# A change to a kernel

A Trainium2 kernel in raw Bass. Each change is traced through the code before it is run; then its result is given, and at the end why.

## The inputs

From the reference program:

~~~python
D_MODEL = 1024
BATCH = 1
SEQ = 512
DEPTH = 1
CTX_LEN = 256
GRID_W = 64
EPS = 1e-6
N_ATTN_HEADS = 8
ATTN_DH = 64
ATTN_DV = 2 * ATTN_DH
ATTN_QK_DIM = N_ATTN_HEADS * 2 * ATTN_DH
ATTN_V_DIM = N_ATTN_HEADS * ATTN_DV
ATTN_SCALE = ATTN_DH ** -0.5
ATTN_QBLOCK = 128
ROPE_THETA = 10000.0
ROPE_AXIS_DIM = ATTN_DH // 2
D_SSD = D_MODEL
SSD_HEADDIM = 64
SSD_HEADS = D_SSD // SSD_HEADDIM
SSD_GROUPS = 4
SSD_HPG = SSD_HEADS // SSD_GROUPS
SSD_STATE = 128
SSD_CONV_W = 3
SSD_CHUNK = 64
XBC_DIM = D_SSD + 2 * SSD_GROUPS * SSD_STATE
IN_SPLITS = (ATTN_QK_DIM, 2 * ATTN_QK_DIM, 2 * ATTN_QK_DIM + ATTN_V_DIM, 2 * ATTN_QK_DIM + ATTN_V_DIM + D_SSD, 2 * ATTN_QK_DIM + ATTN_V_DIM + D_SSD + XBC_DIM, 2 * ATTN_QK_DIM + ATTN_V_DIM + D_SSD + XBC_DIM + 2 * SSD_HEADS)
IN_COLS = IN_SPLITS[-1] + 2 * D_MODEL
N_EXPERTS = 64
EXPERT_FF = 256
SHARED_FF = 256
TOP_K = 8
N_EXPERT_GROUPS = 8
TOPK_GROUPS = 4
ROUTED_SCALE = 2.5
MOE_BLOCK = 128
DEPTH_2 = 2
HEAD_DIM = 64
def setup_inputs(seed=0):
    out = dict(first_inputs(seed))
    for name, value in second_inputs(seed + 1).items():
        if name != "x":
            out[name + "_2"] = value
    return out
def setup_inputs(seed=0):
    import zlib
    import numpy as np
    out = dict(_drawn_inputs(seed))
    spreads = {}
    factors = {'lam_k2': 2.92, 'd_skip': 2.817, 'conv_b_2': 4.95}
    for name, (base, spread) in spreads.items():
        noise = np.random.default_rng([zlib.crc32(name.encode()), seed]).standard_normal(out[name].shape)
        drawn = base * np.exp(spread * noise) if base else spread * noise
        out[name] = jnp.asarray(drawn.astype(out[name].dtype))
    for name, factor in factors.items():
        out[name] = (out[name] * factor).astype(out[name].dtype)
    return out
~~~

## The kernel

This version passes the check below. Parts that the changes do not touch are left out, as marked.

~~~python
import itertools
import numpy as np
import concourse.bass as bass
from concourse import mybir
from contextlib import ExitStack
F32 = mybir.dt.float32
ACT = mybir.ActivationFunctionType
ALU = mybir.AluOpType
AX = mybir.AxisListType.X
P = 128
D = 1024
KD = D // P
SEQ = 512
NT = SEQ // P
CTX = 256
NC = CTX // P
# ... lines 17 to 23 left out
        self.sem, self.n = sem, 0
# ... lines 25 to 35 left out
class Chip:
# ... lines 37 to 40 left out
        self.placed = {}
# ... lines 42 to 48 left out
        self.ring = Ring(self.sb(ctx, "weights", [P, SLOTS, KD * GW]),
                         [self.sem(f"weights_landed{i}") for i in range(SLOTS)], self.sem("weights_used"))
# ... lines 51 to 53 left out
        self.split = SplitRing(self)
# ... lines 55 to 57 left out
    def sb(self, ctx, name, shape, dt=F32):
        self.uid += 1
        start = (self.nc.sbuf_base + 31) // 32 * 32
        tensor = ctx.enter_context(self.nc.sbuf_tensor(f"{name}_{self.uid}", shape, dt))
        self.placed[id(tensor)] = (tensor, name, start, shape)
        return tensor
    def rounded(self, tensor):
        _, name, start, shape = self.placed[id(tensor)]
        self.uid += 1
        return self.nc.alloc_sbuf_tensor_at(f"{name}_r_{self.uid}", shape, F32R, offset=start)
    def over(self, tensor, name, shape, dt, skip=0):
        _, _, start, _ = self.placed[id(tensor)]
        self.uid += 1
        tensor = self.nc.alloc_sbuf_tensor_at(f"{name}_o_{self.uid}", shape, dt, offset=start + 4 * skip)
        self.placed[id(tensor)] = (tensor, name, start + 4 * skip, shape)
        return tensor
    def sem(self, name):
        self.uid += 1
        s = self.nc.alloc_semaphore(f"{name}_{self.uid}")
        self.sems.append(s)
        return s
# ... lines 79 to 93 left out
        for at, k, w, src in parts:
# ... lines 95 to 114 left out
class SplitRing:
# ... lines 116 to 143 left out
        for i, pair in enumerate(pairs):
# ... lines 145 to 163 left out
    def pair(self, n):
        return self.borrowed[n][0] if n in self.borrowed else self.parts[n % 2]
    def high_ahead(self, c, act):
        if self.lent is None:
            self.buffers(c, None)
        self.high(c, act)
        self.high_made = True
    def low_ahead(self, c, dve):
        self.low(c, dve)
        self.low_made = True
# ... lines 174 to 214 left out
        block = s.enter_context(nc.Block())
        @block.scalar
        def _(act):
            for high, _, values in pairs:
                nc.scalar.activation(high, values, ACT.Copy).then_inc(rounded, 1)
        @block.vector
        def _(dve):
            for n, (high, low, values) in enumerate(pairs):
                dve.wait_ge(rounded, n + 1)
                nc.vector.tensor_tensor(low, values, high.bitcast(F32), ALU.subtract)
# ... lines 225 to 230 left out
        c.split.owed = 0
# ... lines 232 to 253 left out
        block = s.enter_context(nc.Block())
        if ahead:
            @block.sync
            def _(sp):
                c.split.ahead(sp, ahead)
        @block.scalar
        def _(act):
            for t in range(nt):
                act.wait_ge(turned, 2 * t + 2)
                for k in range(4, nk):
                    last = nc.scalar.activation(dst(k, t), turned_block(c, t, k, None), ACT.Copy, scale=gain(k) if gain else 1.0)
                last.then_inc(taken_a, 1)
        @block.vector
        def _(dve):
            for t in range(nt):
                dve.wait_ge(turned, 2 * t + 1)
                for k in range(4):
                    if gain:
                        last = nc.vector.tensor_scalar(dst(k, t), turned_block(c, t, k, None), gain(k), None, ALU.mult)
                    else:
                        last = nc.vector.tensor_copy(dst(k, t), turned_block(c, t, k, None))
                last.then_inc(taken_v, 1)
        @block.tensor
        def _(pe):
            for t in range(nt):
                if t >= 2:
                    pe.wait_ge(taken_v, t - 1)
                    pe.wait_ge(taken_a, t - 1)
                for k in range(nk):
                    b = 2 * (t % 2) + k // 4
                    last = nc.tensor.transpose(c.ps[:, b, (k % 4) * P:(k % 4 + 1) * P], src(t)[:, k * P:(k + 1) * P],
                                               c.ident[:])
                    if k in (3, nk - 1):
                        last.then_inc(turned, 1)
# ... lines 288 to 291 left out
DH = 64
FF = 2816
KF = FF // P
FT = 256
def dilated_attention(c, triples, pair, tiles):
    nc = c.nc
    J = len(triples)
    with ExitStack() as s:
# ... lines 300 to 317 left out
        block = s.enter_context(nc.Block())
# ... lines 319 to 327 left out
        def _(sp):
            c.split.ahead(sp, tiles)
# ... lines 330 to 358 left out
        def _(act):
            for i in range(J + 4):
                if i < J:
                    act.wait_ge(biased, i + 1)
                    nc.scalar.activation(pr[:, i % 3], pr[:, i % 3], ACT.Exp, bias=nm[:, i % 3:i % 3 + 1],
                                         scale=DH ** -0.5, accum_out=total[:, i % 3:i % 3 + 1]).then_inc(expd, 1)
# ... lines 365 to 426 left out
        block = s.enter_context(nc.Block())
        @block.sync
        def _(sp):
            if first:
                first(sp)
            if tables:
                tables[0](sp)
            c.split.load(sp, [tile for tile, _ in jobs])
            if late:
                late(sp)
            if ahead:
                c.split.ahead(sp, ahead)
        if pool_work:
            @block.gpsimd
            def _(pool):
                pool_work(pool, roped, left)
# ... lines 443 to 538 left out
        at = slice(t, t + 1)
# ... lines 540 to 543 left out
class Turn:
    def __init__(self, c, row, xg, rs, rooted, banks, high, low):
        self.row, self.xg, self.rs, self.rooted, self.banks, self.high, self.low = row, xg, rs, rooted, banks, high, low
        self.weighted, self.turned = c.sem("turn_weighted"), c.sem("turn_turned")
        self.highs, self.lows = c.sem("turn_high"), c.sem("turn_low")
    def weigh(self, c, dve, t):
        if t >= 2:
            dve.wait_ge(self.turned, 2 * (t - 1))
        if self.rooted:
            dve.wait_ge(self.rooted, t + 1)
        c.nc.vector.scalar_tensor_tensor(self.xg[:, t % 2], c.x[:, t], self.rs[:, t:t + 1], self.row, ALU.mult, ALU.mult).then_inc(self.weighted, 1)
# ... lines 555 to 591 left out
        at = slice(t, t + 1)
# ... lines 593 to 605 left out
        self.c, self.res, self.rows, self.turn = c, res, rows, turn
    def act(self, act):
        c, res, rows, turn = self.c, self.res, self.rows, self.turn
# ... lines 609 to 625 left out
        c, res, rows = self.c, self.res, self.rows
# ... lines 627 to 664 left out
        c, res, rows, turn = self.c, self.res, self.rows, self.turn
# ... lines 666 to 681 left out
        c, res, rows = self.c, self.res, self.rows
# ... lines 683 to 717 left out
class TurnPlain(Turn):
    def weigh(self, c, dve, t):
        if t >= 2:
            dve.wait_ge(self.turned, 2 * (t - 1))
        dve.wait_ge(self.rooted, t + 1)
        c.nc.vector.tensor_scalar(self.xg[:, t % 2], c.x[:, t], self.rs[:, t:t + 1], None, ALU.mult).then_inc(self.weighted, 1)
    def block(self, c, k, t):
        return c.hT[:, k, t * P:(t + 1) * P], c.ps[:, self.banks(t, k // 4), (k % 4) * P:(k % 4 + 1) * P]
    def out_v(self, c, dve, t):
        dve.wait_ge(self.turned, 2 * t + 1)
        for k in range(4):
            to, frm = self.block(c, k, t)
            c.nc.vector.tensor_scalar(to, frm, c.scale2[:, k:k + 1], c.shift2[:, k:k + 1], ALU.mult, ALU.add)
    def out_a(self, c, act, t):
        act.wait_ge(self.turned, 2 * t + 2)
        for k in range(4, KD):
            to, frm = self.block(c, k, t)
# ... lines 735 to 737 left out
        c, res, rows, turn = self.c, self.res, self.rows, self.turn
# ... lines 739 to 767 left out
def final_product(c, pe, res, place, n):
    weights = []
# ... lines 770 to 784 left out
def project_norm(c, w, groups, lhs, gain, scratch, rows_of, ahead, begun, rows_late=None):
# ... lines 786 to 788 left out
        rows, turn = rows_of(s, scratch[1])
        tail = TailBegun(c, res, rows, turn, begun)
        block = s.enter_context(nc.Block())
        @block.sync
        def _(sp):
            if rows_late:
                rows_late[0](sp)
            c.split.load(sp, group_tiles(w, groups))
            c.split.ahead(sp, ahead, begun.pairs)
        @block.tensor
        def _(pe):
            for i, (g, n) in enumerate(groups[:-1]):
                for hf in range(2):
                    high, low = group_weights(c, pe, n)
                    for t in range(NT):
                        tok = slice(t * P, (t + 1) * P)
                        for j in range(n):
                            mm3(c, c.ps[:, 2 * t + hf], (lhs[0][:, g + j, tok], lhs[1][:, g + j, tok]), (high[:, j], low[:, j]),
                                i == 0 and j == 0, False)
            g, n = groups[-1]
            tail.pe(pe, final_product(c, pe, res, [x[:, g:g + n] for x in lhs], n))
        @block.scalar
        def _(act):
            for i in range(2 * len(groups) + len(begun.pairs)):
                c.split.high(c, act)
            tail.act(act)
        @block.gpsimd
        def _(pool):
            tail.pool(pool)
        @block.vector
        def _(dve):
            for i in range(2 * len(groups) + len(begun.pairs)):
                c.split.low(c, dve)
            if rows_late:
                dve.wait_ge(rows_late[1], rows_late[2])
            tail.dve(dve)
# ... lines 825 to 827 left out
def ffn(c, l, big, src, gain, next_rows, ahead, early, store, opened, following):
    nc, t = c.nc, c.t
    w_up, w_down = t["w_up_2"][l], t["w_down_2"][l]
    with ExitStack() as s:
# ... lines 832 to 858 left out
        block = s.enter_context(nc.Block())
# ... lines 860 to 864 left out
        def _(sp):
            sp.dma_start(columns[:], t["taps_2"][l]).then_inc(taps, 16)
            c.split.load(sp, up_tiles(w_up))
            if early:
                early(sp)
            c.split.load(sp, group_tiles(w_down, DOWN))
            if ahead:
                c.split.ahead(sp, ahead, following.pairs)
            if store:
                for tile in range(NT):
                    sp.wait_ge(res.added, tile + 1)
                    sp.dma_start(store[tile], c.x[:, tile]).then_inc(stored, 16)
                sp.wait_ge(stored, 16 * NT)
# ... lines 878 to 912 left out
        def _(act):
            def lhs_part(i):
# ... lines 915 to 920 left out
                nc.scalar.activation(parts_of(i)[0], gT[:, first:first + n], ACT.Copy).then_inc(lhs_high, 1)
            c.split.high(c, act)
            for f in range(KF + 1):
# ... lines 924 to 927 left out
                if f < KF:
                    for v in range(2):
# ... lines 930 to 932 left out
                        ch = v * KF + f
                        nc.scalar.activation(a[:, f % 2, v], c.ps[:, 2 * (f % 4) + v], ACT.Identity, scale=conv[:, 2, ch:ch + 1],
                                             bias=bias[:, ch:ch + 1]).then_inc(begun, 1)
# ... lines 936 to 954 left out
        def _(pool):
            if next_rows:
                tail.pool(pool)
            else:
                for tile in range(NT):
                    res.root(c, pool, tile)
        @block.vector
        def _(dve):
# ... lines 963 to 968 left out
            for f in range(KF + 1):
                if f >= ready:
                    c.split.low(c, dve)
                if f < KF:
                    for v in range(2):
                        ch = v * KF + f
# ... lines 975 to 977 left out
                    for v in range(2):
                        ch = v * KF + f
# ... lines 980 to 1000 left out
class TurnBeside:
    AFTER = (3, 5, 6, 7)
    BEFORE = {0: ((0, 1), ()), 4: ((2,), (0,)), 6: ((3,), (1,)), 7: ((), (2,))}
# ... lines 1004 to 1016 left out
    def dve(self, dve, i, left):
        weighs, lows = self.BEFORE.get(i, ((), ()))
# ... lines 1019 to 1024 left out
class ForgetBeside:
# ... lines 1026 to 1032 left out
    def sp(self, sp):
        t, fx = self.t, self.fx
        sp.dma_start(fx.tri[:, 0], t["tri"][0]).then_inc(self.landed, 16)
        sp.dma_start(fx.tri[:, 1], t["tri"][4]).then_inc(self.landed, 16)
        sp.dma_start(fx.tri[:, 2], t["causal"]).then_inc(self.landed, 16)
        sp.dma_start(self.bf[:], t["b_f_2"].unsqueeze(0).to_broadcast([P, B_HEADS])).then_inc(self.landed, 16)
# ... lines 1039 to 1053 left out
    def act(self, act, i):
        c, fx = self.c, self.fx
        if i == 3:
            act.wait_ge(self.ready, 1)
            c.nc.scalar.activation(fx.e, fx.e, ACT.Exp, scale=-1.0).then_inc(self.ready, 1)
            act.wait_ge(self.ready, 2)
            c.nc.scalar.activation(fx.e, fx.e, ACT.Ln, bias=1.0).then_inc(self.ready, 1)
        if i == 6:
            act.wait_ge(self.summed, 1)
            c.nc.scalar.activation(fx.chigh[:], c.ps[0:3 * B_HEADS, 4], ACT.Copy).then_inc(self.parted, 1)
# ... lines 1064 to 1100 left out
        self.tri = c.over(rows, "triangles", [P, 3, P], F32, D + SEQ)
        self.prepared, self.cleared = c.sem("fox_prepared"), c.sem("fox_cleared")
    def more(self, c):
        at = c.split.highs % 2
# ... lines 1105 to 1132 left out
def fox(c, t, room):
    nc = c.nc
    U = B_HEADS * NT
# ... lines 1136 to 1139 left out
    with ExitStack() as s:
# ... lines 1141 to 1151 left out
        block = s.enter_context(nc.Block())
# ... lines 1153 to 1155 left out
        def _(sp):
            c.split.ahead(sp, group_tiles(t["w_o_b_2"][0], [(0, 4), (4, 4)]))
        @block.gpsimd
        def _(pool):
            room.clear(c, pool, 1)
            pool.wait_ge(room.cleared, 2)
            room.prepare(c, pool, 1)
            for f in range(2, KD):
                pool.wait_ge(scored, 8 * (f - 1))
                room.prepare(c, pool, f)
# ... lines 1166 to 1203 left out
        def _(act):
            for n in range(U + 6):
# ... lines 1206 to 1212 left out
                if 0 <= n - 3 < U:
# ... lines 1214 to 1218 left out
                    nc.scalar.activation(pT[:, NT * (h % 2):NT * (h % 2) + i + 1, i * P:(i + 1) * P],
                                         c.ps[:, 4 + j % 2, 0:(i + 1) * P].rearrange("p (b n) -> p b n", n=P), ACT.Copy).then_inc(copied, 1)
                j = n - 6
                if j >= 0 and j % 8 == 7:
                    f = j // 8
                    act.wait_ge(headed, 2 * f + 2)
                    nc.scalar.activation(oT[0][:, f], c.ps[:, 6 + f % 2], ACT.Copy).then_inc(highed, 1)
# ... lines 1226 to 1250 left out
def block2(c, out, y_dram, acc):
    nc, t = c.nc, c.t
    gains = t["norm_gains_2"]
    def row(sp, dst, src, landed):
        sp.dma_start(dst, src.to_broadcast([P, D])).then_inc(landed, 16)
# ... lines 1256 to 1259 left out
    with ExitStack() as s2:
        kept = [c.over(acc, f"weight_part{i}", [P, PART], F32R, i * PART) for i in range(2)]
        kept += [c.sb(s2, f"weight_part{i}", [P, PART], F32R) for i in range(2, 4)]
        c.split.kept = kept if c.split.highs % 2 else kept[2:4] + kept[0:2]
        rows = c.sb(s2, "norm_rows", [P, 2, D])
# ... lines 1265 to 1285 left out
        with ExitStack() as s:
            plain = c.sb(s, "oT_parts", [P, 2, KA, SEQ])
            rounded = c.rounded(plain)
            pair = [rounded[:, x] for x in range(2)]
# ... lines 1290 to 1342 left out
        with ExitStack() as s:
# ... lines 1344 to 1354 left out
            with ExitStack() as sa:
# ... lines 1356 to 1390 left out
                pair = fox(c, t, room)
# ... lines 1392 to 1405 left out
        c.split.kept = None
# ... lines 1407 to 1453 left out
SSD_H, SSD_G, SSD_P = 16, 4, 64
TC = NC + NT
# ... lines 1456 to 1468 left out
def block1_mixer(c, early):
    nc, t = c.nc, c.t
    w_in = t["w_in"][0]
    with ExitStack() as s1:
# ... lines 1473 to 1482 left out
        with ExitStack() as s:
            xt = c.sb(s, "x_ssd", [P, TC, D])
# ... lines 1485 to 1496 left out
def front(c, h, hc, low, lowc, lam, cond, subln, ssd_gain, yT, xt, btok, bT, cT, taps, bias, loads, conv_first):
    nc, t = c.nc, c.t
    flat = lambda a: a[:].rearrange("p a b -> p (a b)")
    with ExitStack() as s:
# ... lines 1501 to 1530 left out
        block = s.enter_context(nc.Block())
# ... lines 1532 to 1535 left out
        def place(i, z):
            to, tile = dst[i]
            return to[:, 4 * z:4 * z + 4, tile * P:(tile + 1) * P]
        @block.sync
        def _(sp):
# ... lines 1541 to 1553 left out
            sp.dma_start(lv, t["lambdas"].unsqueeze(0).to_broadcast([P, 4, 64])).then_inc(lambda_in, 16)
# ... lines 1555 to 1601 left out
        def _(act):
            def square(i):
                if i:
                    act.wait_ge(summed, i)
                nc.scalar.activation(sq, src[i], ACT.Square, scale=1.0 / 32, accum_out=ss[:, i:i + 1]).then_inc(summed, 1)
            def take(i):
                act.wait_ge(turned, 2 * i + 2)
                nc.scalar.activation(place(i, 1), bank(i, 1), ACT.Copy).then_inc(taken_a, 1)
            def high(k):
                m = mcol[k // 4][:, :, k % 4]
                nc.scalar.activation(h[0][:, k], low[:, k], ACT.Identity, scale=m[:, 0, 0:1], bias=m[:, 1, 0:1]).then_inc(highs, 1)
                nc.scalar.activation(hc[0][:, k], lowc[:, k], ACT.Identity, scale=m[:, 0, 1:2], bias=m[:, 1, 1:2]).then_inc(highs, 1)
# ... lines 1614 to 1637 left out
        def _(pool):
            for n, (a, z) in enumerate(((0, 2), (2, NT), (NT, TC))):
                pool.wait_ge(summed, z)
                nc.gpsimd.tensor_scalar(ss[:, a:z], ss[:, a:z], EPS, None, ALU.add).then_inc(lifted, 1)
                pool.wait_ge(lifted, n + 1)
                pool.wait_ge(halved, 1)
                nc.gpsimd.tensor_tensor(rs[:, a:z], ss[:, a:z], c.half[:, 0:z - a], ALU.pow).then_inc(rooted, 1)
        @block.vector
        def _(dve):
            L = lambda ins: c.vlink(dve, ins)
            def scale(i):
# ... lines 1649 to 1733 left out
def ssd(c, s0, w_in, h, hc, xt, yT, first):
    nc, t = c.nc, c.t
    HG = SSD_H // SSD_G
    GP = HG * SSD_P
# ... lines 1738 to 1740 left out
    da = c.sb(s0, "dt_a", [P, TC, 2 * SSD_H])
    tri = c.sb(s0, "triangles", [P, 5, P])
    LE, GT, GE, LT, ONES = range(5)
    ex = c.sb(s0, "decays", [P, TC, 6 * SSD_H])
# ... lines 1745 to 1747 left out
    with ExitStack() as s:
        btok = c.sb(s, "B_tokens", [P, TC, SSD_G * P])
        with ExitStack() as b:
# ... lines 1751 to 1756 left out
            def loads(sp, landed):
                sp.dma_start(arow[:], t["a_log"].rearrange("a d h -> a (d h)").to_broadcast([P, 2 * SSD_H])).then_inc(landed, 16)
                sp.dma_start(dbias[:], t["dt_bias"].rearrange("a d h -> a (d h)").to_broadcast([P, 2 * SSD_H])).then_inc(landed, 16)
                sp.dma_start(tri[:], t["tri"].rearrange("a p n -> p a n")).then_inc(landed, 16)
                sp.dma_start(drow[:], t["d_skip"].to_broadcast([P, SSD_H])).then_inc(landed, 16)
                return 4
            first(btok, bT, cT, taps, bias, loads, conv_tiles(w_in))
            conv_project(c, w_in, h, hc, xt, bT, cT, btok, taps, bias, yT[:].rearrange("p k n -> p (k n)"))
            with ExitStack() as bb:
                z = c.sb(bb, "z", [P, TC, 2 * SSD_H])
                raw = c.sb(bb, "dt_raw", [2 * SSD_H, CTX + SEQ])
# ... lines 1768 to 1775 left out
                def _(sp):
                    c.split.load(sp, dt_tiles(w_in))
                @block.tensor
                def _(pe):
                    w = c.split.take(pe)
                    for bank, parts, n in ((3, hc, CTX), (4, h, SEQ)):
                        for k in range(KD):
                            last = mm3(c, c.ps[0:2 * SSD_H, bank, 0:n], [a[:, k * 32:(k + 1) * 32] for a in w], [a[:, k] for a in parts], k == 0, k == KD - 1)
                        last.then_inc(across, 1)
                    pe.wait_ge(rawed, 2)
                    for tile in range(TC):
                        last = nc.tensor.transpose(c.ps[:, 0, tile * 32:(tile + 1) * 32], raw[:, tile * P:(tile + 1) * P], c.ident[0:32, 0:32])
                    last.then_inc(done, 1)
                    pe.wait_ge(step, 5)
                    for half in range(2):
                        out = c.ps[:, 1 + half, 0:18 * SSD_H].rearrange("p (t n) -> p t n", t=3)
                        for n, (m, c0, w) in enumerate(((LE, 0, 16), (GT, 0, 16), (GE, 16, 16), (LT, 16, 16), (ONES, 0, 32))):
                            last = nc.tensor.matmul(out[:, :, 16 * n:16 * n + w], tri[:, m], da[:, 3 * half:3 * half + 3, c0:c0 + w],
                                                    start=True, stop=True)
                        last.then_inc(summed, 1)
                @block.scalar
                def _(act):
                    c.split.high(c, act)
                    nc.scalar.activation(arow[:], arow[:], ACT.Exp).then_inc(step, 1)
                    for n, (bank, a, z) in enumerate(((3, 0, CTX), (4, CTX, CTX + SEQ))):
                        act.wait_ge(across, n + 1)
                        nc.scalar.activation(raw[:, a:z], c.ps[0:2 * SSD_H, bank, 0:z - a], ACT.Copy).then_inc(rawed, 1)
                    act.wait_ge(step, 2)
                    nc.scalar.activation(dt[:], dt[:], ACT.Exp, scale=-1.0).then_inc(step, 1)
                    act.wait_ge(step, 3)
                    nc.scalar.activation(dt[:], dt[:], ACT.Ln, bias=1.0).then_inc(step, 1)
                    for n in range(2):
                        act.wait_ge(summed, n + 1)
                        nc.scalar.activation(ex[:, 3 * n:3 * n + 3], c.ps[:, 1 + n, 0:18 * SSD_H], ACT.Exp)
                @block.vector
                def _(dve):
                    c.split.low(c, dve)
                    dve.wait_ge(done, 1)
                    dve.wait_ge(step, 1)
                    c.vlink(dve, nc.vector.tensor_tensor(z[:], c.ps[:, 0, 0:TC * 32].rearrange("p (t h) -> p t h", h=32),
                                                         dbias[:].unsqueeze(1).to_broadcast([P, TC, 32]), ALU.add))
                    nc.vector.scalar_tensor_tensor(dt[:], z[:], -1.0, z[:], ALU.mult, ALU.max).then_inc(step, 1)
                    dve.wait_ge(step, 4)
                    c.vlink(dve, nc.vector.scalar_tensor_tensor(dt[:], z[:], 0.0, dt[:], ALU.max, ALU.add))
# ... lines 1820 to 1830 stand in the diff
            lent = [x_parts[:].rearrange("p t d -> p (t d)")[:, i * PART:(i + 1) * PART] for i in range(2)]
            more = [gate_parts[:].rearrange("p t d -> p (t d)"), xt_parts[:]]
            c.split.kept = more + lent if c.split.highs % 2 else lent + more
            plan = []
            for n in range(5):
                plan.append((0, n, max(n - 1, 0), max(n - 2, 0) if n else None))
                plan.append((1, (1, 0, 5, 4, 3)[n], (3, 3, 2, 1, 0)[n], (None, 3, 3, 2, 1)[n]))
# ... lines 1838 to 1850 stand in the diff
                        last = nc.tensor.matmul(c.ps[:, 2 * (i % 2) + g // 2, (g % 2) * GP:(g % 2 + 1) * GP],
                                                btok[:, ch, g * P:(g + 1) * P], xw[:, i % 2, g * GP:(g + 1) * GP], start=True, stop=True)
                    last.then_inc(outer, 1)
# ... lines 1854 to 1871 stand in the diff
                    psum = c.ps[:, 2 * (i % 2):2 * (i % 2) + 2].rearrange("p b n -> p (b n)")
                    if frm is None:
                        dve.wait_ge(outer, i + 1)
                        nc.vector.tensor_copy(new, psum).then_inc(kept, 1)
                    else:
                        L(nc.vector.tensor_tensor(new.rearrange("p (h q) -> p h q", q=SSD_P), hs[d][:, frm].rearrange("p (h q) -> p h q", q=SSD_P),
# ... lines 1878 to 1895 stand in the diff
        diag = c.sem("so_diagonal")
        ready = c.sem("so_ready")
        z_done = c.sem("so_z")
        silud = c.sem("so_silu")
        gated = c.sem("so_gated")
        squared = c.sem("so_squared")
# ... lines 1902 to 1913 stand in the diff
        @block.gpsimd
        def _(pool):
            def root(j):
                at = slice(j, j + 1)
                pool.wait_ge(squared, j + 1)
# ... lines 1919 to 1935 stand in the diff
                root(j)
        @block.tensor
        def _(pe):
            for i in range(U + 1):
                if i < U:
                    tile, g = units[i]
                    b = 4 * (i % 2)
                    pe.wait_ge(spread, i + 1)
                    if i >= 2:
                        pe.wait_ge(ready, i - 1)
                        pe.wait_ge(silud, i - 1)
                    tok = slice(tile * P, (tile + 1) * P)
                    nc.tensor.matmul(c.ps[:, b, 0:P], bT[:, g, CTX + tile * P:CTX + (tile + 1) * P], cT[:, g, tok], start=True, stop=True)
                    nc.tensor.matmul(c.ps[:, b + 1], tri[:, GT], spin[:, i % 3, 0], start=True, stop=True)
                    nc.tensor.matmul(c.ps[:, b + 2], tri[:, LT], spin[:, i % 3, 1], start=True, stop=True)
                    for d in range(2):
                        last = nc.tensor.matmul(c.ps[:, b + 3, d * GP:(d + 1) * GP], cT[:, g, tok], hs[d][:, tile, g * GP:(g + 1) * GP],
                                                start=True, stop=True)
                    last.then_inc(done, 1)
                if i:
                    j = i - 1
                    b = 4 * (j % 2)
                    pe.wait_ge(mixed, j + 1)
                    for hd in range(HG):
                        at = slice(hd * SSD_P, (hd + 1) * SSD_P)
                        for d in range(2):
                            last = nc.tensor.matmul(c.ps[:, b, GP + hd * SSD_P:GP + (hd + 1) * SSD_P], spin[:, j % 3, d, hd],
                                                    xd[:, j % 3, d, at], start=d == 0, stop=d == 1)
                    last.then_inc(diag, 1)
                if i < U:
                    if tile == 0:
                        w = [a[:].rearrange("p (k n) -> p k n", n=GP) for a in c.split.take(pe)]
                    pe.wait_ge(expd, i + 1)
                    for k in range(KD):
                        last = mm3(c, c.ps[:, 4 * (i % 2) + 1, 0:GP], [a[:, k, tok] for a in h], [a[:, k] for a in w], k == 0, k == KD - 1)
                    last.then_inc(z_done, 1)
        @block.scalar
        def _(act):
            def square(j):
# ... lines 1975 to 1977 left out
                nc.scalar.activation(sq, rows_of(j), ACT.Square, scale=1.0 / 16, accum_out=rs[:, j:j + 1]).then_inc(squared, 1)
            c.split.high(c, act)
            for i in range(U):
                b = 4 * (i % 2)
                act.wait_ge(done, i + 1)
                nc.scalar.activation(spin[:, i % 3].rearrange("p d h n -> p (d h n)"), c.ps[:, b + 1:b + 3].rearrange("p b n -> p (b n)"), ACT.Exp).then_inc(expd, 1)
# ... lines 1984 to 1988 left out
                nc.scalar.activation(sz[i % 2], c.ps[:, b + 1, 0:GP], ACT.Silu).then_inc(silud, 1)
# ... lines 1990 to 1992 left out
        def _(dve):
            L = lambda ins: c.vlink(dve, ins)
            def norm(j):
                dve.wait_ge(rooted, j + 1)
                nc.vector.tensor_scalar(rows_of(j), rows_of(j), rs[:, j:j + 1], None, ALU.mult)
            c.split.low(c, dve)
            for i in range(U + 1):
# ... lines 2000 to 2008 left out
                if i:
                    j = i - 1
                    tile, g = units[j]
                    ch = tile + NC
# ... lines 2013 to 2021 left out
                    nc.vector.tensor_tensor(rows_of(j), skip, c.ps[:, 4 * (j % 2), GP:2 * GP], ALU.add).then_inc(ready, 1)
# ... lines 2023 to 2027 left out
                if i:
                    dve.wait_ge(ready, j + 1)
                    dve.wait_ge(silud, j + 1)
                    nc.vector.tensor_tensor(rows_of(j), rows_of(j), sz[j % 2], ALU.mult).then_inc(gated, 1)
# ... lines 2032 to 2035 left out
    c.split.kept = None
def z_tiles(w_in):
    GP = D // SSD_G
# ... lines 2039 to 2043 left out
def conv_project(c, w_in, h, hc, xt, bT, cT, btok, taps, bias, scratch):
# ... lines 2045 to 2048 left out
    with ExitStack() as s:
# ... lines 2050 to 2059 left out
        block = s.enter_context(nc.Block())
# ... lines 2061 to 2065 left out
        def _(sp):
            c.split.load(sp, conv_tiles(w_in))
            c.split.ahead(sp, dt_tiles(w_in))
# ... lines 2069 to 2092 left out
        def _(act):
            c.split.high(c, act)
            for i in range(N + 2):
# ... lines 2096 to 2109 left out
                if i and i - 1 < 12:
                    j = i - 1
                    act.wait_ge(turned, j + 1)
                    nc.scalar.activation(tokens(j, 4, 6), c.ps[:, 5 + 2 * (j % 2), 0:2 * P].rearrange("p (t n) -> p t n", n=P), ACT.Copy).then_inc(taken_a, 1)
# ... lines 2114 to 2197 left out
def diff_units(c, hh, qT, qp, kh, kl, v, o_low, o_parts, ss, lam, gcol, scratch, following):
    nc = c.nc
    ALL = CTX + SEQ
    units = [(tile, h) for tile in range(NT) for h in range(4)]
    U = len(units)
    first_half, second_half = slice(0, 64), slice(64, P)
    with ExitStack() as s:
# ... lines 2205 to 2226 left out
        block = s.enter_context(nc.Block())
# ... lines 2228 to 2231 left out
        def _(sp):
            c.split.ahead(sp, following)
# ... lines 2234 to 2315 left out
        def _(act):
            def take_out(m):
                act.wait_ge(out_turned, m + 1)
                nc.scalar.activation(place(o_low, m), c.ps[:, 7, 3 * P:4 * P], ACT.Copy, scale=gcol[:]).then_inc(out_full, 1)
            def high_out(m):
                act.wait_ge(out_full, m + 1)
                nc.scalar.activation(place(o_high, m), place(o_low, m), ACT.Copy).then_inc(out_high, 1)
            for i in range(1, U + 6):
                j, e = i - 3, i - 1
                if 0 <= j < U:
# ... lines 2326 to 2328 left out
                    nc.scalar.activation(prT[:, j % 2].rearrange("p t n -> p (t n)"), c.ps[:, 6:8].rearrange("p b n -> p (b n)")[:, 0:ALL], ACT.Copy).then_inc(copied, 1)
# ... lines 2330 to 2336 left out
                if 0 <= j < U:
# ... lines 2338 to 2342 left out
                    nc.scalar.activation(ob[:, j % 3], c.ps[:, 7, 2 * P:3 * P], ACT.Copy, scale=rl[:, j % 4, 0:1]).then_inc(boxed, 1)
                if j >= 3:
                    take_out(j - 3)
                if 0 <= j < U:
                    act.wait_ge(boxed, j + 1)
                    nc.scalar.activation(sq, ob[:, j % 3], ACT.Square, scale=P ** -0.5, accum_out=ss[:, j:j + 1]).then_inc(squared, 1)
# ... lines 2349 to 2379 left out
def merge(c, w_in, h, yT, o_parts, cond, early):
    nc, t = c.nc, c.t
    with ExitStack() as s:
        mT = c.sb(s, "mergedT", [P, KD, SEQ])
        x_back = c.sem("x_back")
        with ExitStack() as b:
# ... lines 2386 to 2407 left out
            STEPS = 4 * KD
# ... lines 2409 to 2414 left out
            def _(sp):
                c.split.load(sp, merge_tiles(c))
                c.split.load(sp, group_tiles(t["w_out"][0], groups))
                sp.wait_ge(c.split.low_ready, len(c.split.sizes))
                early.load(c, sp)
            @block.gpsimd
            def _(pool):
                for j in range(STEPS):
                    if j == 2:
                        for i, kind in enumerate((2, 5)):
                            nc.gpsimd.dma_start(c.gate[:, i], t["b_ada"][:, kind * D:(kind + 1) * D].to_broadcast([P, D])).then_inc(bias_in, 16)
                    if j >= 2:
                        pool.wait_ge(stepped, j - 1)
                    nc.gpsimd.dma_start(stage[j % 2], t["ada_late"][j // 2][:, j % 2]).then_inc(late_in[j % 2], 16)
                pool.wait_ge(stepped, STEPS)
                for i, name in enumerate(("g_post_mix", "g_post_ffn")):
                    nc.gpsimd.dma_start(stage[i], t[name].to_broadcast([P, D])).then_inc(post_in, 16)
                pool.wait_ge(finished, 6)
                nc.gpsimd.dma_start(c.x[:], t["x"][0].rearrange("(t p) d -> p t d", p=P)).then_inc(x_back, 16)
                tail.pool(pool)
            @block.tensor
            def _(pe):
# ... lines 2437 to 2446 left out
                for i in range(KD):
                    b0 = 4 * (i % 2)
                    for pair in range(2):
# ... lines 2450 to 2465 left out
                        last.then_inc(gates if pair == 0 else done, 1)
# ... lines 2467 to 2480 left out
            def _(act):
                c.split.high(c, act)
                c.split.high(c, act)
                for high, _, values in y_halves:
                    nc.scalar.activation(high, values, ACT.Copy).then_inc(y_high, 1)
# ... lines 2486 to 2497 left out
                for n, at in enumerate(pieces):
                    if n == 2:
                        act.wait_ge(left, KD)
                    nc.scalar.activation(o_parts[0][:, at], mT[:, at], ACT.Copy).then_inc(m_high, 1)
# ... lines 2502 to 2505 left out
            def _(dve):
# ... lines 2507 to 2538 left out
                plan = iter(range(STEPS))
# ... lines 2540 to 2578 left out
EXPERTS, TOP_K, GROUPS, TOP_GROUPS, EF = 64, 8, 8, 4, 256
# ... lines 2580 to 2582 left out
TABLE = MOST_BLOCKS + 8
# ... lines 2584 to 2593 left out
def experts(c, s, h_dram, table, y_dram, acc, early):
# ... lines 2595 to 2599 left out
    LE, LT, ONES = range(3)
# ... lines 2601 to 2623 left out
    tri = carve([3, P])
    bias, small, iota = carve([E]), carve([64 + 8]), carve([TABLE])
    init = carve([TABLE, 4], I32)
    sg, sel, mask, key, wt, dest = (carve([NT, E]) for _ in range(6))
    top = carve([NT * GROUPS, 8])
    gs = carve([NT, GROUPS])
    tot, cnt, nbw, over, start = carve([NT]), carve([4], parts=E), carve([P], parts=E), carve([TABLE], parts=E), carve([E])
    got = carve([2, NT, TOP_K])
    nrow, even = carve([TABLE], parts=1), carve([TABLE], parts=1)
    at = used[0]
    pick = carve([2, TOP_K, E])
    by_expert = carve([SEQ], parts=E)
    pair, equal = carve([NT, GROUPS * GROUPS], at=at), carve([NT, GROUPS * GROUPS], at=at + 256)
    late, nth = carve([NT, E], at=at + 512), carve([NT, E], at=at + 768)
    squared = lambda a: a.rearrange("p t (i j) -> p t i j", j=GROUPS)
    pair, equal = squared(pair), squared(equal)
# ... lines 2640 to 2656 left out
    def load_gate_up(sp, n):
        i = n % SETS
        for v, (w, sem) in enumerate(((gate_w, gate_in), (up_w, up_in))):
# ... lines 2660 to 2662 left out
    def ahead(sp):
        for i, m in enumerate((0, 3, 4)):
            sp.dma_start(tri[:, i], t["tri"][m]).then_inc(landed, 16)
        sp.dma_start(bias, t["router_bias"].to_broadcast([P, E])).then_inc(landed, 16)
        sp.dma_start(pay, t["payload"]).then_inc(landed, 16)
        sp.dma_start(small, t["rank"].to_broadcast([P, 72])).then_inc(landed, 16)
        sp.dma_start(iota, t["blocks"].to_broadcast([P, TABLE])).then_inc(landed, 16)
# ... lines 2670 to 2707 left out
    with ExitStack() as sb:
        block = sb.enter_context(nc.Block())
# ... lines 2710 to 2713 left out
        def _(sp):
# ... lines 2715 to 2727 left out
            def weights(p, b):
# ... lines 2729 to 2860 left out
        def _(pe):
# ... lines 2862 to 2904 left out
            mm1(c.ps[0:E, 0, 6 * E:6 * E + 1], tri[0:E, LE, 0:E], nbw[:, 0:1], start=True, stop=True).then_inc(summed, 1)
# ... lines 2906 to 2910 left out
            mm1(c.ps[0:1, 7, 0:TABLE], tri[0:E, ONES, 0:1], over, start=True, stop=True).then_inc(numbered, 1)
# ... lines 2912 to 3013 left out
        def _(act):
            x_bank = c.ps[:, 5:7].rearrange("p b (k n) -> p (b k) n", n=P)
            y_bank = c.ps[:, 3:5].rearrange("p b n -> p (b n)")
            def round_gate_up(n):
# ... lines 3018 to 3020 left out
                for v, landed in enumerate((gate_in, up_in)):
                    act.wait_ge(landed[i], 16 * (n // SETS + 1))
                    nc.scalar.activation(gu_high[n % 2][:, v], gu[i][:, v], ACT.Copy).then_inc(gu_rounded, 1)
            def round_down(n):
# ... lines 3025 to 3027 left out
                nc.scalar.activation(wd_high[n % 2][:], wd[n % SETS], ACT.Copy).then_inc(d_rounded, 1)
            def round_x(n):
# ... lines 3030 to 3032 left out
                nc.scalar.activation(x_high[n % 2][:], x_bank, ACT.Copy).then_inc(x_rounded, 1)
            def round_hid(n):
# ... lines 3035 to 3037 left out
                nc.scalar.activation(hid_high[n % 2][:], c.ps[:, 2, 0:2 * P].rearrange("p (k n) -> p k n", n=P), ACT.Copy).then_inc(hid_rounded, 1)
# ... lines 3039 to 3255 left out
def combine_norm(c, y_dram, acc, turn, rows, load_row, ahead, room):
    nc = c.nc
    HALF = TOP_K // 2
    with ExitStack() as s:
# ... lines 3260 to 3268 left out
        block = s.enter_context(nc.Block())
# ... lines 3270 to 3273 left out
        def _(sp):
            for t in range(NT):
                for half in range(2):
                    u = 2 * t + half
                    if t >= 2:
                        sp.wait_ge(halved if half else summed, t - 1)
                    if half and t >= 2:
                        sp.wait_ge(totalled, t - 1)
                    for z in range(2):
                        sp.dma_start(got[:, u % 4, 2 * z:2 * z + 2], src[t][:, half * HALF + 2 * z:half * HALF + 2 * z + 2]).then_inc(landed[u % 4][z], 16)
                if t == 0:
                    load_row(sp, row_landed)
            c.split.ahead(sp, ahead)
        @block.tensor
        def _(pe):
# ... lines 3289 to 3300 left out
            def spin(t):
# ... lines 3302 to 3339 left out
        def _(pool):
            def root(t):
                at = slice(t, t + 1)
                pool.wait_ge(squared, t + 1)
                nc.gpsimd.tensor_scalar(mean[:, at], mean[:, at], EPS, None, ALU.add).then_inc(lifted, 1)
                pool.wait_ge(lifted, t + 1)
                nc.gpsimd.tensor_tensor(rs[:, at], mean[:, at], c.half[:, 0:1], ALU.pow).then_inc(rooted, 1)
            for t in range(NT):
                root(t)
                rows.root(c, pool, t)
        @block.vector
        def _(dve):
# ... lines 3352 to 3366 left out
            def weigh(t):
                dve.wait_ge(added, t + 1)
                if t == 0:
                    dve.wait_ge(row_landed, 16)
                turn.weigh(c, dve, t)
# ... lines 3372 to 3433 left out
    t = {k.split("_", 1)[1]: nc.dram_tensor(k, v.shape, mybir.dt.from_np(v.dtype), kind="ExternalInput").ap() for k, v in arrays.items()}
# ... lines 3435 to 3438 left out
~~~

## The check

Each version is built for the chip and then run in the instruction-level simulator with its race detector on. The run must end, and the outputs must be finite and agree with the reference within bounds. A version can fail by a data race, a semaphore race, a deadlock, NaN or inf, wrong values, a read of memory that it has not written, or a refusal by the build. The simulator fills memory that was never written with NaN and refuses most reads of bytes that still belong to an earlier tile.

## Change 1, to the kernel above

~~~diff
--- before.py
+++ after.py
@@ -1820,11 +1820,31 @@
                     c.vlink(dve, nc.vector.tensor_scalar(arow[:], arow[:], -1.0, None, ALU.mult))
                     nc.vector.tensor_tensor(da[:], dt[:], arow[:].unsqueeze(1).to_broadcast([P, TC, 32]), ALU.mult).then_inc(step, 1)
         c.split.kept = None
+        units = [(tile, g) for g in range(SSD_G) for tile in range(NT)]
+        spin = c.over(btok, "dt_a_masked", [P, 3, 2, HG, P], F32)
+        xd = c.over(btok, "x_dt", [P, 3, 2, GP], F32, 3 * 2 * HG * P + P + 2 * GP + SSD_G * NT)
+        heads4 = lambda a: a.rearrange("p (h q) -> p h q", q=SSD_P)
+        spread = c.sem("so_spread")
+        def rows_of(i):
+            tile, g = units[i]
+            return xt[:, tile + NC, g * GP:(g + 1) * GP]
+        def spread_spin(spin, i):
+            tile, g = units[i]
+            for d, m in ((0, LE), (1, GE)):
+                nc.gpsimd.tensor_tensor(spin[:, d], tri[:, m:m + 1].to_broadcast([P, HG, P]),
+                                        da[:, tile + NC, 16 * d + HG * g:16 * d + HG * (g + 1)].unsqueeze(2).to_broadcast([P, HG, P]), ALU.mult)
+        def spread_x(xd, i):
+            tile, g = units[i]
+            for d in range(2):
+                last = nc.gpsimd.tensor_tensor(heads4(xd[:, d]), heads4(rows_of(i)),
+                                               dt[:, tile + NC, 16 * d + HG * g:16 * d + HG * (g + 1)].unsqueeze(2).to_broadcast([P, HG, SSD_P]), ALU.mult)
+            last.then_inc(spread, 1)
         with ExitStack() as b:
             wt = c.sb(b, "end_weights", [P, TC, 2 * SSD_H])
             xw = c.sb(b, "x_weighted", [P, 2, D])
-            weighted = c.sem("st_weighted")
+            weighted = [c.sem(f"st_weighted{i}") for i in range(2)]
             outer = c.sem("st_outer")
+            wt_ready = c.sem("st_weights")
             kept = c.sem("st_kept")
             block = b.enter_context(nc.Block())
             x_parts, gate_parts, xt_parts = c.rounded(c.x), c.rounded(c.gate), c.over(xt, "xt_part", [P, PART], F32R)
@@ -1838,13 +1858,39 @@
             @block.sync
             def _(sp):
                 c.split.ahead(sp, z_tiles(w_in))
+            def weighs(i):
+                d, ch, _, _ = plan[i]
+                return xw[:, i % 2], xt[:, ch], wt[:, ch, 16 * d:16 * d + 16]
             @block.scalar
             def _(act):
-                c.split.high_ahead(c, act)
+                act.wait_ge(wt_ready, 2)
+                for i in range(1, len(plan), 2):
+                    if i >= 2:
+                        act.wait_ge(outer, i - 1)
+                    to, rows, weights = weighs(i)
+                    for hd in range(SSD_H):
+                        at = slice(hd * SSD_P, (hd + 1) * SSD_P)
+                        last = nc.scalar.activation(to[:, at], rows[:, at], ACT.Copy, scale=weights[:, hd:hd + 1])
+                    last.then_inc(weighted[1], 1)
+                    if i == 3:
+                        c.split.high_ahead(c, act)
+            @block.gpsimd
+            def _(pool):
+                pool.wait_ge(wt_ready, 2)
+                for i in range(0, len(plan), 2):
+                    if i >= 2:
+                        pool.wait_ge(outer, i - 1)
+                    if i == 8:
+                        spread_spin(spin[:, 0], 0)
+                    to, rows, weights = weighs(i)
+                    nc.gpsimd.tensor_tensor(to.rearrange("p (h q) -> p h q", q=SSD_P), rows.rearrange("p (h q) -> p h q", q=SSD_P),
+                                            weights.unsqueeze(2).to_broadcast([P, SSD_H, SSD_P]), ALU.mult).then_inc(weighted[0], 1)
+                pool.wait_ge(outer, len(plan) - 1)
+                spread_x(xd[:, 0], 0)
             @block.tensor
             def _(pe):
                 for i, (d, ch, _, _) in enumerate(plan):
-                    pe.wait_ge(weighted, i + 1)
+                    pe.wait_ge(weighted[i % 2], i // 2 + 1)
                     if i >= 2:
                         pe.wait_ge(kept, i - 1)
                     for g in range(SSD_G):
@@ -1854,18 +1900,9 @@
             @block.vector
             def _(dve):
                 L = lambda ins: c.vlink(dve, ins)
-                nc.vector.tensor_tensor(wt[:, :, 0:16], dt[:, :, 0:16], ex[:, :, 16:32], ALU.mult)
-                L(nc.vector.tensor_tensor(wt[:, :, 16:32], dt[:, :, 16:32], ex[:, :, 48:64], ALU.mult))
-                def weigh(i):
-                    d, ch, _, _ = plan[i]
-                    if i >= 2:
-                        dve.wait_ge(outer, i - 1)
-                    nc.vector.tensor_tensor(xw[:, i % 2].rearrange("p (h q) -> p h q", q=SSD_P), xt[:, ch].rearrange("p (h q) -> p h q", q=SSD_P),
-                                            wt[:, ch, 16 * d:16 * d + 16].unsqueeze(2).to_broadcast([P, SSD_H, SSD_P]), ALU.mult).then_inc(weighted, 1)
-                weigh(0)
+                nc.vector.tensor_tensor(wt[:, :, 0:16], dt[:, :, 0:16], ex[:, :, 16:32], ALU.mult).then_inc(wt_ready, 1)
+                nc.vector.tensor_tensor(wt[:, :, 16:32], dt[:, :, 16:32], ex[:, :, 48:64], ALU.mult).then_inc(wt_ready, 1)
                 for i, (d, ch, to, frm) in enumerate(plan):
-                    if i + 1 < len(plan):
-                        weigh(i + 1)
                     if i >= 2:
                         dve.wait_ge(kept, i - 1)
                     new = hs[d][:, to]
@@ -1878,18 +1915,19 @@
                                                   ex[:, ch, 64 + 16 * d:80 + 16 * d].unsqueeze(2).to_broadcast([P, SSD_H, SSD_P]), ALU.mult))
                         dve.wait_ge(outer, i + 1)
                         nc.vector.tensor_tensor(new, new, psum, ALU.add).then_inc(kept, 1)
-                c.split.low_ahead(c, dve)
+                    if i == 3:
+                        c.split.low_ahead(c, dve)
     with ExitStack() as s:
-        spin = c.sb(s, "dt_a_masked", [P, 3, 2, HG, P])
-        xd = c.sb(s, "x_dt", [P, 3, 2, GP])
+        kept_rooms = [c.sb(s, "dt_a_masked_room", [P, 3, 2, HG, P])]
         cb_own = c.sb(s, "masked_CB", [P, P])
         off = c.sb(s, "from_states", [P, 2 * GP])
         rs = c.sb(s, "z_rstd", [P, SSD_G * NT])
+        kept_rooms.append(c.sb(s, "x_dt_room", [P, 3, 2, GP]))
+        assert [c.placed[id(a)][2] for a in kept_rooms] == [c.placed[id(a)][2] for a in (spin, xd)]
         lent = [bT[:, i, 0:CTX] for i in range(SSD_G)]
         sz, sq, skip = lent[0:2], lent[2], lent[3]
         cb = [cb_own[:].unsqueeze(1), tri[:, ONES:ONES + 1]]
         c.split.buffers(c, s)
-        spread = c.sem("so_spread")
         done = c.sem("so_products")
         expd = c.sem("so_exp")
         mixed = c.sem("so_mixed")
@@ -1902,12 +1940,7 @@
         lifted = c.sem("so_lifted")
         rooted = c.sem("so_rooted")
         block = s.enter_context(nc.Block())
-        units = [(tile, g) for g in range(SSD_G) for tile in range(NT)]
         U = len(units)
-        heads4 = lambda a: a.rearrange("p (h q) -> p h q", q=SSD_P)
-        def rows_of(i):
-            tile, g = units[i]
-            return xt[:, tile + NC, g * GP:(g + 1) * GP]
         @block.sync
         def _(sp):
             c.split.load(sp, z_tiles(w_in))
@@ -1919,17 +1952,11 @@
                 nc.gpsimd.tensor_scalar(rs[:, at], rs[:, at], EPS, None, ALU.add).then_inc(lifted, 1)
                 pool.wait_ge(lifted, j + 1)
                 nc.gpsimd.tensor_tensor(rs[:, at], rs[:, at], c.half[:, 0:1], ALU.pow).then_inc(rooted, 1)
-            for i, (tile, g) in enumerate(units):
-                ch = tile + NC
+            for i in range(1, U):
                 if i >= 3:
                     pool.wait_ge(diag, i - 2)
-                for d, m in ((0, LE), (1, GE)):
-                    nc.gpsimd.tensor_tensor(spin[:, i % 3, d], tri[:, m:m + 1].to_broadcast([P, HG, P]),
-                                            da[:, ch, 16 * d + HG * g:16 * d + HG * (g + 1)].unsqueeze(2).to_broadcast([P, HG, P]), ALU.mult)
-                for d in range(2):
-                    last = nc.gpsimd.tensor_tensor(heads4(xd[:, i % 3, d]), heads4(rows_of(i)),
-                                                   dt[:, ch, 16 * d + HG * g:16 * d + HG * (g + 1)].unsqueeze(2).to_broadcast([P, HG, SSD_P]), ALU.mult)
-                last.then_inc(spread, 1)
+                spread_spin(spin[:, i % 3], i)
+                spread_x(xd[:, i % 3], i)
                 if i >= 3:
                     root(i - 3)
             for j in range(U - 3, U):
~~~

### Trace

**Step 1. The hunks in order.**
- Hunk 1 moves `units`, `rows_of`, `heads4` and `spread` up. It makes `spin` and `xd` overlays of `btok` (`c.over`), adds `spread_spin`/`spread_x`, splits `weighted` into two semaphores, and adds `wt_ready`.
- Hunk 2 moves the weighing of `xw` from VectorE to ScalarE (odd i) and GpSimd (even i). `high_ahead` moves to after i == 3, and GpSimd prepares unit 0 of the later block.
- Hunk 3 changes VectorE: `wt` announced through `wt_ready`, `weigh` removed.
- Hunk 4 moves `low_ahead` to after i == 3, and replaces `spin`/`xd` allocation by rooms plus an assert.
- Hunks 5 and 6 drop the moved definitions, and the later GpSimd loop starts at unit 1.

**Step 2. Addresses, relative to the start of `btok`.**
`btok` is [P, 6, 512] F32: bytes 0–12288. The scope `b` then places `wt`, 6·32·4 = 768 bytes (12288–13056), and `xw`, 8192 bytes (slot 0 at 13056–17152, slot 1 at 17152–21248).
`spin` is 3·2·4·128 = 3072 words, exactly 0–12288, with slot 0 at 0–4096. `xd` skips 3072 + 128 + 512 + 16 = 3728 words, so it starts at 14912, with slot 0 at 14912–16960.
In the later scope the room is at 0–12288, `cb_own` to 12800, `off` to 14848, `rs` (64 bytes) to 14912, then the `xd` room. Every boundary is a multiple of 32. `btok` was the first allocation of its scope and the room is the first of the next, so both assert terms agree, provided the left-out lines place nothing lasting in between.

**Step 3. The plan, by hand.**
Channels for i = 0..9: 0, 1, 1, 0, 2, 5, 3, 4, 4, 3. The `frm` values are None, None, 0, 3, 0, 3, 1, 2, 2, 1.

**Step 4. Does `spread_spin(spin[:, 0], 0)` overwrite `btok` that is still needed?**
Slot 0 covers bytes 0–4096, which are channels 0 and 1 (2048 bytes each). Their last product is i = 3. GpSimd issues the write at i == 8 after `pool.wait_ge(outer, i - 1)`, i.e. outer ≥ 7: products 0 to 6 complete. Products 7, 8 and 9 read channels 4, 4 and 3, at 6144 and above. That wait leaves no reader of the bytes.

**Step 5. Does `spread_x(xd[:, 0], 0)` overwrite `xw`?**
Its bytes lie wholly within `xw` slot 0. The last reader is product 8. `pool.wait_ge(outer, len(plan) - 1)` is outer ≥ 9, so products 0 to 8 are complete. Product 9 reads slot 1, from 17152. `wt` ends at 13056, so ScalarE's late scale reads are also clear of it.

**Step 6. Weighing and its waits.**
GpSimd i = 0 needs only `wt_ready` ≥ 2; two VectorE increments exist, so 2 means both halves of `wt`. ScalarE i = 1 is the same. GpSimd i = 2 waits outer ≥ 1 (product 0 done, slot 0 free); ScalarE i = 3 waits outer ≥ 2 (product 1 done, slot 1 free); i = 9 waits outer ≥ 8 (product 7 done).
TensorE waits `weighted[i % 2]` ≥ i//2 + 1: 1, 1, 2, 2, …, 5, 5. Each semaphore has a single incrementing engine, with five increments.
ScalarE increments only on the last of 16 activations. The Trainium skill's PSUM page calls that queue strict FIFO, and the increment is attached to an engine instruction, so the sixteenth finishing covers the earlier ones.

**Step 7. Operand legality.**
`scale=weights[:, hd:hd+1]` is a [P, 1] SBUF operand; the ScalarE page of the Trainium skill allows a per-partition pointer scale, and bias is not needed. The output is 64 columns of `xw`, and sixteen heads cover 1024. GpSimd operands `xw`, `xt`, `wt`, `tri`, `da`, `dt`, `spin` and `xd` are all SBUF, so its lack of a PSUM port does not matter.

**Step 8. Can the moved split work corrupt `xt`?**
`xt_parts` overlays the first PART words of `xt`. A z part is KD·GP = 2048 words, the size of the whole `gate` part, so it covers channels 0 and 1. Weighing reads those at i = 0..3, on two engines now.
Question: does `low_ahead` come too early? On VectorE it follows the i = 3 add, which waits outer ≥ 4: products 0 to 3 done, hence weighs 0 to 3 done. So even if the low part lands in `xt`, no reader remains; `rows_of` uses tile + NC, channels 2 and up.
`high_ahead` comes after ScalarE's own weigh 3, while GpSimd weigh 2 of channel 1 could still run. The older code issued that high at the start of the block with no ordering against the weighs, and it passed, so its destination is not channels 0–1. The body of `high` is left out, but nothing printed changes its destination.

**Step 9. Deadlock?**
ScalarE: weighs 1 and 3, then high, which needs the weights landed from sync's `ahead`. VectorE at i = 3 needs outer 4, which needs weighs 0 to 3 and kept ≥ 2. VectorE has already given those, and gives kept 4 before the low. The low needs the high, which comes after weigh 3 only. Weigh 5 then needs outer ≥ 4, already reached. Product 5 needs kept ≥ 4. GpSimd's i == 8 preparation waits only on outer ≥ 7. No cycle appears.

**Step 10. VectorE after removal.**
The link on `wt` went with the `weigh` that read it; VectorE no longer reads `wt`. State updates keep `dve.wait_ge(kept, i - 1)`: i = 2 reads `hs[0][:, 0]` written at i = 0, kept ≥ 1; i = 9 reads slot 1 of direction 1 written at i = 7, kept ≥ 8. The in-place product remains under `L`. PSUM banks alternate 0–1 and 2–3, with TensorE waiting kept ≥ i − 1.

**Step 11. The `spread` count across blocks.**
Unit 0 contributes 1 in the first block; the later loop `range(1, U)` contributes 15. TensorE waits i + 1, up to 16. `spread_spin` carries no increment, but the final `spread_x` instruction on GpSimd does, and each Q7 core works its instructions in order, so its all-core completion covers them. Unit 1 writes slot 1 and unit 2 slot 2, fresh; unit 3 waits diag ≥ 1 before slot 0. `root(i - 3)` runs 0 to 12, then U − 3 onward.
`cb_own`, `off` and `rs` do not touch 14912–16960 or 0–4096, so the prepared data survives. The rooms only reserve bytes; no printed instruction clears them.

**Step 12. Weighing.**
No fault follows from the printed lines. The riskiest new access is `spread_x` writing into `xw` slot 0, closed by `pool.wait_ge(outer, len(plan) - 1)`; next, if it lands in `xt` at all, is the early low part, closed by `dve.wait_ge(outer, i + 1)` at i = 3. Residual doubt sits in the left-out split-ring bodies and in reservations between the two scopes. The forecast is that the version should pass.

Verdict before the run: it passes the check (chance of passing: 86 in 100).

### Result

The version passed the check. It also gave the right result on a Trainium2 chip.

## Why change 1 passed

A near version read memory that it had not written, or went out of bounds:

~~~text
RuntimeError: Attempt to read data for sbuf tensor dt_a_masked_111 (id: 50) accessed memory that's potentially conflicting with
  - spin_first_o_98_1727 (line 71, 
~~~

From that version to this one:

~~~diff
--- before.py
+++ after.py
@@ -1822,6 +1822,6 @@
         c.split.kept = None
         units = [(tile, g) for g in range(SSD_G) for tile in range(NT)]
-        spin_first = c.over(btok, "spin_first", [P, 2, HG, P], F32)
-        xd_first = c.over(btok, "x_dt_first", [P, 2, GP], F32, 3 * 2 * HG * P + P + 2 * GP + SSD_G * NT)
+        spin = c.over(btok, "dt_a_masked", [P, 3, 2, HG, P], F32)
+        xd = c.over(btok, "x_dt", [P, 3, 2, GP], F32, 3 * 2 * HG * P + P + 2 * GP + SSD_G * NT)
         heads4 = lambda a: a.rearrange("p (h q) -> p h q", q=SSD_P)
         spread = c.sem("so_spread")
@@ -1882,10 +1882,10 @@
                         pool.wait_ge(outer, i - 1)
                     if i == 8:
-                        spread_spin(spin_first, 0)
+                        spread_spin(spin[:, 0], 0)
                     to, rows, weights = weighs(i)
                     nc.gpsimd.tensor_tensor(to.rearrange("p (h q) -> p h q", q=SSD_P), rows.rearrange("p (h q) -> p h q", q=SSD_P),
                                             weights.unsqueeze(2).to_broadcast([P, SSD_H, SSD_P]), ALU.mult).then_inc(weighted[0], 1)
                 pool.wait_ge(outer, len(plan) - 1)
-                spread_x(xd_first, 0)
+                spread_x(xd[:, 0], 0)
             @block.tensor
             def _(pe):
@@ -1919,11 +1919,10 @@
                         c.split.low_ahead(c, dve)
     with ExitStack() as s:
-        spin = c.sb(s, "dt_a_masked", [P, 3, 2, HG, P])
+        kept_rooms = [c.sb(s, "dt_a_masked_room", [P, 3, 2, HG, P])]
         cb_own = c.sb(s, "masked_CB", [P, P])
         off = c.sb(s, "from_states", [P, 2 * GP])
         rs = c.sb(s, "z_rstd", [P, SSD_G * NT])
-        xd = c.sb(s, "x_dt", [P, 3, 2, GP])
-        starts = [[c.placed[id(a)][2] for a in pair] for pair in ((spin, spin_first), (xd, xd_first))]
-        assert starts[0][0] == starts[0][1] and starts[1][0] == starts[1][1]
+        kept_rooms.append(c.sb(s, "x_dt_room", [P, 3, 2, GP]))
+        assert [c.placed[id(a)][2] for a in kept_rooms] == [c.placed[id(a)][2] for a in (spin, xd)]
         lent = [bT[:, i, 0:CTX] for i in range(SSD_G)]
         sz, sq, skip = lent[0:2], lent[2], lent[3]
~~~

The likeliest break was unit 0's data, written in one scope and read in the next. `spread_spin(spin[:, 0], 0)` and `spread_x(xd[:, 0], 0)` write bytes that `kept_rooms` later reserves, and TensorE reads them as `spin[:, i % 3, ...]` and `xd[:, j % 3, ...]`.

The rule comes from the message: bytes last written under one tensor are refused in most reads under a later tensor placed over them, even at the same address. In the near version GpSimd wrote `spin_first`, then `c.sb(s, "dt_a_masked", ...)` made a second tensor there. Its read is named against `spin_first_o_98_1727`, although that version asserted equal starts. The pair `xd_first`/`xd` has the same form; its refusal was not run.

Here `spin = c.over(btok, "dt_a_masked", [P, 3, 2, HG, P], F32)` and the matching `xd` are created once, with all three slots, and serve both blocks. The rooms `dt_a_masked_room` and `x_dt_room` are never read or written in the printed lines; `dt_a_masked_room` keeps `cb_own`, `off` and `rs` off the `spin` bytes, and they end where `xd` starts.

The older owners are finished: `pool.wait_ge(outer, i - 1)` at i = 8 covers the `btok` channels 0 and 1, last used by product 3. `pool.wait_ge(outer, len(plan) - 1)` covers `xw` slot 0, last used by product 8.

The trace in hindsight. The forecast was right. Steps 4 and 5 decided it by showing the old readers done. Step 11 came nearest to the near version's fault with "The rooms only reserve bytes", but never asked under which tensor unit 0 is written and read; that question went unasked.

The run settles the doubt of step 2, that nothing lasting is placed between the scopes, since the assert held. Step 8's claim that the high part avoids channels 0–1 rested on the older code passing and on the left-out body of `high`; the pass shows no race in the simulator, and the chip run gave the right result.

To carry over. When a change prepares data through an overlay before a later scope reserves the same bytes, check that the later reads use the very tensor that was written; equal start addresses are not enough for this checker.
